# A change to a kernel

A Trainium2 kernel in raw Bass. Each change is traced through the code before it is run; then its result is given, and at the end why.

## The inputs

From the reference program:

~~~python
D_MODEL = 1024
BATCH = 1
SEQ = 512
DEPTH = 1
POOL_WINDOWS = (2, 4, 8, 16)
POOL_GROUPS = len(POOL_WINDOWS)
POOL_GROUP_W = 128
POOL_W = POOL_GROUPS * POOL_GROUP_W
N_HEADS = 8
HEAD_DIM = 64
N_KV_GROUPS = 2
HEADS_PER_GROUP = N_HEADS // N_KV_GROUPS
ATTN_W = N_HEADS * HEAD_DIM
KV_W = N_KV_GROUPS * HEAD_DIM
N_KV_SLOTS = 6
N_NSA_BRANCHES = 3
CMP_BLOCK = 32
CMP_STRIDE = 16
CMP_HIDDEN = 128
SEL_BLOCK = 64
N_SELECT = 16
WINDOW = 512
QUERY_CHUNK = 16
ROPE_THETA = 500000.0
ROT_DIM = HEAD_DIM // 4
N_MERGE = 2
D_FF = 2816
CONV_WIDTH = 3
IN_W = POOL_W + ATTN_W + N_KV_SLOTS * KV_W + N_HEADS * N_NSA_BRANCHES + N_MERGE * D_MODEL
RMS_EPS = 1e-6
NEG_INF = -1e30
SEL_FORCE = 1e9
DEPTH_2 = 2
CHUNK = 64
Q_BLOCK = 128
EPS = 1e-6
GLA_HEADS = 4
GLA_DK = 64
GLA_DV = 128
GLA_RANK = 16
GLA_TAU = 16.0
DSA_HEADS = 4
DSA_HD = 128
IDX_HEADS = 8
IDX_HD = 64
TOPK_MAX = 256
DIFF_HEADS = 4
DIFF_HD = 64
BR_W = 512
N_BRANCH = 3
N_IN = int(sum(SIZES))
F32 = jnp.float32
def setup_inputs(seed=0):
    out = dict(first_inputs(seed))
    for name, value in second_inputs(seed + 1).items():
        if name != "x":
            out[name + "_2"] = value
    return out
def setup_inputs(seed=0):
    import zlib
    import numpy as np
    out = dict(_drawn_inputs(seed))
    spreads = {}
    factors = {'q_norm_g': 8.0,
     'k_norm_g': 8.0,
     'conv_b': 8.0,
     'norm_g_2': 2.858,
     'gla_ba_2': 2.958,
     'gla_norm_g_2': 7.579,
     'dsa_qn_g_2': 8.0,
     'dsa_kn_g_2': 8.0,
     'diff_qn_g_2': 8.0,
     'diff_kn_g_2': 8.0,
     'diff_lq1_2': 3.294,
     'diff_lk1_2': 8.0,
     'diff_lk2_2': 8.0}
    for name, (base, spread) in spreads.items():
        noise = np.random.default_rng([zlib.crc32(name.encode()), seed]).standard_normal(out[name].shape)
        drawn = base * np.exp(spread * noise) if base else spread * noise
        out[name] = jnp.asarray(drawn.astype(out[name].dtype))
    for name, factor in factors.items():
        out[name] = (out[name] * factor).astype(out[name].dtype)
    return out
~~~

## The kernel

This version passes the check below. Parts that the changes do not touch are left out, as marked.

~~~python
from contextlib import ExitStack
import numpy as np
import concourse.bass as bass
from concourse import mybir
F32 = mybir.dt.float32
F32R = mybir.dt.float32r
BF16 = mybir.dt.bfloat16
I32 = mybir.dt.int32
ALU = mybir.AluOpType
ACT = mybir.ActivationFunctionType
AX = mybir.AxisListType
P = 128
S = 512
D = 1024
KT = D // P
QT = S // P
# ... lines 17 to 31 left out
STEP = 384
# ... lines 33 to 35 left out
SC_AT = (0, 128, 0, 0)
V_MIX, V_FFN, V_N2 = 0, 8, 16
# ... lines 38 to 44 left out
NVEC = 274
# ... lines 46 to 51 left out
NCST = 506
M_ID, M_TRI, M_CH, M_CMP = 0, 128, 256, 384
NMSK = 512
# ... lines 55 to 67 left out
def positions(sections):
    at, c, t = {}, 0, 0
    for name, n, per in sections:
        at[name] = (c, n, t, per)
# ... lines 72 to 87 left out
def two_block_kernel(nc, x_in, pos_in, w_in, vec_in, cst_in, msk_in, cmpw_in, small_in, out):
    with ExitStack() as ctx:
        def sb(name, shape, dt):
            return ctx.enter_context(nc.sbuf_tensor(name, shape, dt))
        def sem(name):
            return ctx.enter_context(nc.semaphore(name))
        xT = sb("xT", [P, KT, S], F32)
# ... lines 95 to 99 left out
        vec, cst, msk = sb("vec", [P, NVEC], F32), sb("cst", [P, NCST], F32), sb("msk", [P, NMSK], BF16)
        stat = sb("stat", [P, 64], F32)
        nst = sb("nst", [P, 240], F32)
        alr_f = sb("alr_f", [P, S], F32)
        pp = [ctx.enter_context(nc.psum_tensor(f"pp{i}", [P, S], F32)) for i in range(2)]
        ps = [ctx.enter_context(nc.psum_tensor(f"ps{i}", [P, S], F32)) for i in range(2)]
        pt = [ctx.enter_context(nc.psum_tensor(f"pt{i}", [P, S], F32)) for i in range(2)]
        po = [ctx.enter_context(nc.psum_tensor(f"po{i}", [P, S], F32)) for i in range(2)]
        def wv(at, *dims):
            n = int(np.prod(dims))
            v = work[:, at:at + n]
            if len(dims) == 2:
                v = v.rearrange("p (a b) -> p a b", a=dims[0])
            elif len(dims) == 3:
                v = v.rearrange("p (a b c) -> p a b c", a=dims[0], b=dims[1])
            return v
        def rv(at, *dims):
            n = int(np.prod(dims))
            v = split[:, at:at + n]
# ... lines 119 to 123 left out
        def col(c, n=1):
            return vec[:, c:c + n]
# ... lines 126 to 135 left out
        x_in_sem = [sem(f"x_in{i}") for i in range(5)]
        late_in, warm = sem("late_in"), sem("warm")
# ... lines 138 to 143 stand in the diff
        inv_ready, inv_spread, t_ready = sem("inv_ready"), sem("inv_spread"), sem("t_ready")
        h_free, nrm_hi, nrm_lo = sem("h_free"), sem("nrm_hi"), sem("nrm_lo")
# ... lines 146 to 170 left out
        u_done, state_ready, gla_o = sem("u_done"), sem("state_ready"), sem("gla_o")
        out_done = sem("out_done")
# ... lines 173 to 179 stand in the diff
        o_turned, o_sq, o_sum, o_gated = sem("o_turned"), sem("o_sq"), sem("o_sum"), sem("o_gated")
        go_out, y_scaled, gates_in = sem("go_out"), sem("y_scaled"), sem("gates_in")
# ... lines 182 to 202 left out
        def dve_conv(dve, c, slot):
            dve.wait_ge(w_hi, c + 1)
            nc.vector.tensor_tensor(wlo[:, slot, :], wraw[:, slot, :], whi[:, slot, :].bitcast(F32),
                                    ALU.subtract).then_inc(w_lo, 1)
# ... lines 207 to 310 left out
        def act_tiles(act, name, l, evacuate, only=None):
# ... lines 312 to 329 left out
        def dve_next(dve, name, l, after=None):
# ... lines 331 to 342 left out
        def squares(n, k):
            if n == 0:
                return wv(2048 + 512 * k, S)
            return wv(norm_at(n, 2), S) if k == 0 else wv(norm_at(n, k % 2), S)
# ... lines 347 to 350 left out
        def swap_tile(n):
            name, l, at = (("cmp", None, 1), ("up0", None, 3), ("iq", 0, 3), ("iq", 1, 3))[n]
            return section(name, l)[2] + at
        HALVES = slice(0, 256), slice(256, 512)
        def act_high(act, n, k):
            if k == 7:
                act.wait_ge(x_half, n)
                nc.scalar.activation(hhi[:, k, HALVES[0]], xT[:, k, HALVES[0]], ACT.Copy, scale=gain(n, k)).then_inc(xg_half, 1)
            part = HALVES[1] if k == 7 else slice(0, S)
            act.wait_ge(x_ready, KT * ((0, 0, 3, 4)[n]) + k + 1)
            nc.scalar.activation(hhi[:, k, part], xT[:, k, part], ACT.Copy, scale=gain(n, k)).then_inc(xg_hi, 1)
        def act_square(act, n, k):
            if k >= 3:
                act.wait_ge(sq_acc, 7 * n + k - 2)
            nc.scalar.activation(squares(n, k), xT[:, k, :], ACT.Square, scale=D ** -0.5).then_inc(sq_ready, 1)
            if n >= 2 and k % 4 == 3:
                act.dma_start(out[:, k - 3:k + 1, :], xT[:, k - 3:k + 1, :]).then_inc(x_kept, 16)
        def dve_last(dve, n, t, bank):
            dve.wait_ge(mm_done, t + 1)
            for half, signal in zip(HALVES, (x_half, x_ready)):
                nc.vector.tensor_tensor(xT[:, 7, half], xT[:, 7, half], bank[:, half], ALU.add).then_inc(signal, 1)
# ... lines 372 to 381 left out
        def pool_squares(pool, n):
            acc = squares(n, 0)
            for k in range(1, KT - 2):
                pool.wait_ge(sq_ready, KT * n + k + 1)
                pool.drain()
                nc.gpsimd.tensor_tensor(acc, acc, squares(n, k), ALU.add).then_inc(sq_acc, 1)
        def pe_sums(pe, n):
            if n == 0:
                pe.wait_ge(sq_two, 1)
                pe.wait_ge(const_in, 16)
            else:
                pe.wait_ge(sq_acc, 7 * (n + 1))
# ... lines 394 to 435 left out
        def act_root(act, n):
            act.wait_ge(ss_done, n + 1)
            if n < 2:
                nc.scalar.activation(squares(n, 0), ps[0][:, :], ACT.Abs_reciprocal_sqrt, bias=con(C_EPS)).then_inc(root_ready, 1)
# ... lines 440 to 484 left out
        q_tm, tm_sq = xT[:, 0:4, :], [xT[:, 4 + b, :] for b in range(2)]
        v_f, g_f = wv(6144, 4, 256), wv(7168, 4, 24)
        vc_f = wv(7296, P)
# ... lines 488 to 497 left out
        ang, kk, both, pos_f = wv(6144, 40), wv(6208, 40), wv(6272, 80), wv(6400, QT + 1)
        red, redc = both[:, 0:40], both[:, 40:80]
        rope_tmp = [xT[:, 6 + y // 2, 256 * (y % 2):256 * (y % 2) + 256] for y in range(4)]
# ... lines 501 to 506 stand in the diff
        cw2 = wv(T + 6208, 2, P)
        hidr = work[:, T + 6464:T + 6720].rearrange("p (g t n) -> p g t n", g=2, t=4)
        cp_f = work[:, T:T + 1024].rearrange("p (i g m) -> p i g m", i=4, g=2)
        ct_f = [wv(T + 512 * g, S) for g in range(2)]
        poolw = wv(T + 1024, 4, P)
        mg_f = [wv(4096 + 512 * j, S) for j in range(6)] + [wv(7424 + 512 * j, S) for j in range(2)]
        mg_f += [xT[:, j, :] for j in range(6)] + [alr_f[:, :], wv(11264, S)]
        v32 = xT[:, 6:8, :].rearrange("p a b -> p (a b)").rearrange("p (i n) -> p i n", i=QT)
# ... lines 515 to 537 left out
        z_b, cq_tm, ck_tm, z_c = xT[:, 0:4, :], xT[:, 4:8, :], wv(4096, 4, S), wv(6144, 4, S)
        o_tm, osq_f = xT[:, 4:8, :], wv(14848, S)
        p2_f = [wv(14592, P), wv(13568, 256), wv(14080, 384), wv(13568, S)]
        gate_c = [xT[:, j, :] for j in range(4)] + [wv(4096 + 512 * j, S) for j in range(4)]
        a_f, z_a, br2_f, gsq_f = wv(4096, 4, S), wv(8192, 4, S), wv(12288, 2, S), wv(13312, S)
        gate_a = [wv(6144 + 512 * j, S) for j in range(4)] + [wv(10240 + 512 * j, S) for j in range(4)]
# ... lines 544 to 550 stand in the diff
        r1 = [nst[:, 232 + 4 * b:236 + 4 * b] for b in range(2)]
        def sq_c(x):
            return wv(10240 + 512 * x, S) if x < 4 else wv(13312 + 512 * (x - 4), S)
# ... lines 554 to 569 left out
        def hid_rows(kv):
            return slice(64 * kv, 64 * kv + 2 * N_CMP)
# ... lines 572 to 621 left out
        def pe_score_pair(pe, s, i):
            t, b, w, n, at = s // 2, s % 2, P * (i + 1), 8 * s + 2 * i, SC_AT[i]
# ... lines 624 to 635 left out
        def pe_mask_pair(bank, s, rows, at_mask):
            for g in range(2):
                for i in rows:
                    at = SC_AT[i] + i * P
# ... lines 640 to 690 left out
        def pe_turn_pair(pe, s, kbs):
# ... lines 692 to 696 left out
            for g in range(2):
                if n >= 2:
                    pe.wait_ge((pt_hi, pt_lo)[g], n)
                for kb in kbs:
                    for i in range(kb, QT):
                        at = (i - kb) * P + (turn_at(kb) if len(kbs) > 1 else 0)
# ... lines 703 to 705 left out
        def act_pt_pair(act, s, kbs):
            act.wait_ge(tr_done, 8 * s + 2 * kbs[0] + len(kbs))
            for kb in kbs:
                for i in range(kb, QT):
                    at = (i - kb) * P + (turn_at(kb) if len(kbs) > 1 else 0)
                    last = nc.scalar.activation(turned(s, 0, kb, i), pt[0][:, at:at + P], ACT.Copy)
            last.then_inc(pt_hi, 2 * len(kbs))
        def dve_pt_pair(dve, s, kbs):
            dve.wait_ge(tr_done, 8 * s + 2 * kbs[0] + 2 * len(kbs))
            for kb in kbs:
                for i in range(kb, QT):
                    at = (i - kb) * P + (turn_at(kb) if len(kbs) > 1 else 0)
                    last = nc.vector.tensor_copy(turned(s, 1, kb, i), pt[1][:, at:at + P])
            last.then_inc(pt_lo, 2 * len(kbs))
        def pe_pv_pair(pe, s, kb):
# ... lines 721 to 729 left out
            for i in range(kb, QT):
                for g in range(2):
                    at = P * b + 64 * g
                    last = nc.tensor.matmul(po[g][y_rows(g), i * P:i * P + P], v32[:, kb, at:at + 64], turned(s, g, kb, i),
                                            start=(b + kb + i == 0), stop=False)
                    if kb == QT - 1:
                        last.then_inc(pv_done, 1)
# ... lines 737 to 745 stand in the diff
            act.wait_ge(tr_done, 4 * v + kb + 1)
            nc.scalar.activation(pt_r[v % 2][0][:, KOFF[kb]:KOFF[kb] + w], pt[kb % 2][:, 0:w],
                                 ACT.Copy).then_inc(pt_hi, 1)
        def dve_pt(dve, v, kb):
            w = S - P * kb
            dve.wait_ge(pt_hi, 4 * v + kb + 1)
            nc.vector.tensor_tensor(pt_r[v % 2][1][:, KOFF[kb]:KOFF[kb] + w], pt[kb % 2][:, 0:w],
# ... lines 753 to 765 left out
        def copy_to(dst, func=ACT.Copy, **kw):
            return lambda bank, n, m: nc.scalar.activation(tile(dst, n), bank[:, :], func, **kw)
        def tile(v, n):
            return v[:, n, :] if isinstance(n, int) else v[:, bass.ds(n, 1), :].rearrange("p a s -> p (a s)")
        def gated_add(dve, t0, first, gate, branch, n, par, merged_tile):
# ... lines 771 to 773 left out
            else:
                nc.vector.tensor_tensor(branch[:, par, :], gate, branch[:, par, :], ALU.mult)
                dve.drain()
                nc.vector.tensor_tensor(merged_tile, merged_tile, branch[:, par, :], ALU.add).then_inc(post, 1)
# ... lines 778 to 809 left out
        def act_out(act, name, l, dst, norm):
            c0, _, t0, _ = section(name, l)
            par0, slot0 = par_of(name, l)
            for n in range(KT):
                if n < 7:
                    act.wait_ge(mm_done, t0 + n + 1)
                    nc.scalar.activation(dst[:, n, :], pp[(par0 + n) % 2][:, :], ACT.Copy).then_inc(evac, 1)
# ... lines 817 to 822 left out
        def dve_out(dve, name, l, src, norm):
            c0, _, t0, _ = section(name, l)
            par0, slot0 = par_of(name, l)
            for n in range(KT):
# ... lines 827 to 832 left out
                if n == 7:
                    dve_last(dve, norm, t0 + n, pp[(par0 + n) % 2])
                    dve.wait_ge(sq_acc, 7 * norm + 5)
                    for x in range(KT - 2, KT):
                        dve.wait_ge(sq_ready, KT * norm + x + 1)
                        dve.drain()
                        nc.vector.tensor_tensor(squares(norm, 0), squares(norm, 0), squares(norm, x), ALU.add).then_inc(sq_acc, 1)
                    dve_conv(dve, c0 + 5, (slot0 + 3) % 2)
        def dve_add_x(dve, src, n, t):
            dve.wait_ge(evac, t + 1)
            nc.vector.tensor_tensor(tile(xT, n), tile(xT, n), tile(src, n), ALU.add).then_inc(x_ready, 1)
        def y_rows(g):
            return slice(64 * g, 64 * g + 64)
# ... lines 846 to 865 left out
        def act_tm_tile(act, name, l, n, dst, func=ACT.Copy, convert=True):
# ... lines 867 to 872 left out
            nc.scalar.activation(dst, src, func).then_inc(evac, 1)
# ... lines 874 to 898 left out
        def act_wide(act, name, l, i, dst, func=ACT.Copy):
# ... lines 900 to 903 left out
            nc.scalar.activation(dst, src, func).then_inc(evac, 1)
# ... lines 905 to 922 left out
        def act_t(act, n, dst, bank, gain):
            act.wait_ge(t_done, n + 1)
            nc.scalar.activation(dst, bank[:, :], ACT.Copy, scale=gain).then_inc(t_hi, 1)
# ... lines 926 to 968 left out
        def pe_dots(pe, l, p):
            i, hp, e = 1 + p // 4, p % 4, 24 * l + 2 * p
# ... lines 971 to 990 left out
        def dve_accumulate(dve, l, p):
            i, e = 1 + p // 4, 24 * l + 2 * p
            w, sc = P * (i + 1), sc_f[1 + p // 4]
            for g in range(2):
                hd = 2 * (p % 4) + g
# ... lines 996 to 999 left out
                else:
                    dve.drain()
                    nc.vector.scalar_tensor_tensor(out=sc, in0=r, scalar=iw_f[:, i, hd:hd + 1], in1=sc,
                                                   op0=ALU.mult, op1=ALU.add).then_inc(ix_acc, 1)
# ... lines 1004 to 1016 left out
        def pe_score_diff(pe, l, s, i):
            n, w, at = 4 * (U1 + 12 * l + 4) + 8 * s + 2 * i, P * (i + 1), SC_AT[i]
# ... lines 1019 to 1030 left out
        def act_exp_diff(act, l, s, rows):
            n = 4 * (U1 + 12 * l + 4) + 8 * s
            for g in range(2):
                act.wait_ge(mx_ready, n + bank_no(rows[0], g))
                for i in rows:
                    w, c = P * (i + 1), 2 * i + g
                    dst = p2_f[i] if g else attn(s)[:, STEP * i:STEP * i + w]
# ... lines 1038 to 1064 left out
        def dve_sums(dve, base, parts, sq, ss):
            for h in range(4):
                dve.wait_ge(ln_sq, base + h + 1)
                last = nc.vector.tensor_reduce(ss[:, parts * 4 * h:parts * 4 * h + 4 * parts],
                                               sq(h).rearrange("p (a d) -> p a d", a=4 * parts), AX.X, ALU.add)
# ... lines 1070 to 1076 left out
        def y_parts(pe, n):
            return lambda k, x: pe.wait_ge(y_lo, 4 + 4 * n + x + 1)
        def key_bank(s):
# ... lines 1080 to 1085 stand in the diff
                pe_raw(pe, 2 + l, "iq", l, j, j + 1)
            for p in range(12):
                pe_wide(pe, "bq" if p < 8 else "bk", l, p % 8, ready=h_ready(pe, 2 + l) if p in (0, 4) else None)
                if p == 0:
                    pe.wait_ge(evac, section("ikg", l)[2] + 1)
                    for i in range(QT):
                        last = nc.tensor.transpose(pt[0][:, 480 + 8 * i:488 + 8 * i], alr_f[64:72, i * P:i * P + P],
# ... lines 1093 to 1108 left out
            pe_t(pe, po[0], q_tm_l[:, 0, :])
            pe_t(pe, po[1], k_tm_l[:, 0, :])
# ... lines 1111 to 1151 left out
            for s in range(4 + 1):
                if s < 4:
                    pe.wait_ge(t_lo, tb + 2 * s + 2)
                for i in range(QT):
# ... lines 1156 to 1163 left out
                    for kb in diff_values(s, i) if s >= 1 and i > 0 else ():
# ... lines 1165 to 1168 left out
                        pe_pv_tm(pe, v0 + s - 1, s - 1, kb, po[(s - 1) % 2])
                    if s >= 1 and diff_turns(s, i):
                        pe_turn_attn(pe, l, v0 + s - 1, s - 1, diff_turns(s, i))
                    if s < 3 and i == 1:
                        if s == 2:
                            pe.wait_ge(o_turned, 4 * l + 1)
                        pe_t(pe, po[s % 2], cq_tm[:, s + 1, :])
# ... lines 1176 to 1183 left out
            pe_pv_tm(pe, v0 + 3, 3, 3, po[1])
            for p in range(4):
                pe_wide(pe, "gv", l, p)
# ... lines 1187 to 1194 stand in the diff
            for x in range(4):
                pe.wait_ge(y_scaled, 8 * l + x + 1)
                pe_t(pe, D_BANKS[x], o_tm[:, x, :])
# ... lines 1198 to 1202 left out
            for hp in range(2):
                for i in range(QT):
                    nc.tensor.matmul(po[0][:, 8 * hp + 2 * i:8 * hp + 2 * i + 2], la_f[:, i, hp * P:hp * P + P],
                                     con(C_IND, 2), start=True, stop=True)
            pe.wait_ge(la_split, l + 1)
            for y in range(2):
                for x in range(2):
                    last = nc.tensor.matmul(pt[x][:, :], sufr, la_r[y][:, 512 * x:512 * x + 512], start=(y == 0), stop=(y == 1))
            last.then_inc(suf_done, 1)
# ... lines 1212 to 1241 stand in the diff
            for x in range(4):
                pe_t_tokens(pe, D_BANKS[x], a_f, x)
# ... lines 1244 to 1249 left out
        def act_layer(act, l):
# ... lines 1251 to 1254 left out
            for half in range(2):
                nc.scalar.activation(ik_f[y_rows(half), :], pp[par0][0:64, :], ACT.Copy)
            nc.scalar.activation(alr_f[64:72, :], pp[par0][64:72, :], ACT.Copy)
            nc.scalar.activation(alr_f[0:16, :], pp[par0][96:112, :], ACT.Copy)
# ... lines 1259 to 1285 left out
            for x in range(4):
                nc.scalar.activation(xT[:, 4 + x, :], q_tm_l[:, x, :], ACT.Square).then_inc(ln_sq, 1)
# ... lines 1288 to 1291 left out
            for x in range(4):
                nc.scalar.activation(xT[:, x, :], k_tm_l[:, x, :], ACT.Square).then_inc(ln_sq, 1)
# ... lines 1294 to 1384 left out
            act.dma_start(wa2_f, small_in[:, 6 * P + 256 * l:6 * P + 256 * l + 256]).then_inc(wa2_in, 16)
# ... lines 1386 to 1392 left out
            for x in range(2):
                nc.scalar.activation(za_f[:, 2 * x:2 * x + 2, :].rearrange("p a b -> p (a b)"), pt[x][:, :], ACT.Abs)
            act_after_first(act, "gv", l)
            for x in range(4):
                act_t(act, tb + 8 + x, yr[0][:, x, :], D_BANKS[x], con(C_1ML + l))
            nc.scalar.activation(wv(4096, 4 * S), wv(4096, 4 * S), ACT.Sigmoid).then_inc(gates_in, 1)
            for i in range(2, 4):
                act_wide(act, "gv", l, i, gv_f[:, i, :])
# ... lines 1401 to 1408 left out
            for x in range(2):
                nc.scalar.activation(za_f[:, 2 * x:2 * x + 2, :].rearrange("p a b -> p (a b)"), pt[x][:, :], ACT.Exp)
            nc.scalar.activation(dec_f, po[0][:, 0:16].rearrange("p (a b) -> p a b", a=2), ACT.Exp,
# ... lines 1412 to 1414 left out
            for c in range(8 + 1):
                t, half = IN_TWO[c] if c < 8 else (0, 0)
# ... lines 1417 to 1429 stand in the diff
                if c == 5:
                    act_after_first(act, "gz", l)
# ... lines 1432 to 1438 left out
            for x in range(4):
                act_t(act, tb + 12 + x, ya[0][:, x, :], D_BANKS[x], col(V_GLA + l))
# ... lines 1441 to 1459 left out
        def act_o(act, t):
            for g in range(2):
                act.wait_ge(o_done, 2 * t + g + 1)
                nc.scalar.activation(q_f[y_rows(g), t, :], po[g][y_rows(g), :], ACT.Copy).then_inc(o_out, 1)
# ... lines 1464 to 1487 left out
        def dve_layer(dve, l):
# ... lines 1489 to 1624 left out
            dve_conv(dve, c0 + 2, slot0)
            for x in range(4):
                dve_t(dve, tb + 8 + x, [y[:, x, :] for y in yr], D_BANKS[x], con(C_1ML + l))
            dve_conv(dve, c0 + 3, (slot0 + 1) % 2)
            dve.wait_ge(g_exp, l + 1)
            for x in range(2):
                a = la_f[:, 2 * x:2 * x + 2, :].rearrange("p a b -> p (a b)")
                nc.vector.tensor_scalar(a, pt[x][:, :], 0.0, None, ALU.min)
# ... lines 1633 to 1643 left out
            nc.vector.tensor_tensor(kd_f, gk_f, za_f, ALU.mult).then_inc(kdec_ready, 1)
            dve.wait_ge(gates_in, l + 1)
# ... lines 1646 to 1667 stand in the diff
            dve.wait_ge(ln_rt, 4 * l + 4)
            inverse_root(dve, ln_inv[:, 0:16], ln_root[:, 0:16], ln_ss[:, 0:16], P)
# ... lines 1670 to 1675 left out
            for k in range(2):
                dve_conv(dve, c0 + k + 2, (slot0 + k) % 2)
            for x in range(4):
                dve_t(dve, tb + 12 + x, [y[:, x, :] for y in ya], D_BANKS[x], col(V_GLA + l))
            for k in range(2):
                dve_conv(dve, c0 + k + 4, (slot0 + k) % 2)
# ... lines 1682 to 1685 left out
            else:
                c0, _, t0, _ = section("wout2", l)
                par0, slot0 = par_of("wout2", l)
                for n in range(KT - 1):
                    if n in (0, 2):
                        dve_conv(dve, c0 + n // 2 + 2, (slot0 + n // 2) % 2)
                    dve_add_x(dve, prod_f, n, t0 + n)
                dve.wait_ge(mm_done, t0 + KT)
                for half, signal in zip(HALVES, (x_half, x_ready)):
                    nc.vector.tensor_tensor(xT[:, 7, half], xT[:, 7, half], pp[(par0 + 7) % 2][:, half],
                                            ALU.add).then_inc(signal, 1)
            if l == LAYERS - 1:
                stage_end(dve, "dve")
        def dve_gla_sum(dve, l, i):
            dve.wait_ge(o_sq, 8 * l + 4 + i + 1)
            nc.vector.tensor_reduce(ln_ss[:, 4 * i:4 * i + 4], gsq_f.rearrange("p (a d) -> p a d", a=4), AX.X,
                                    ALU.add).then_inc(o_sum, 1)
        def dve_y_dsa(dve, l, s):
            dve.wait_ge(pv_done, U1 + 8 * l + s + 1)
            nc.vector.tensor_tensor(z_b[:, s, :], po[s % 2][:, :], z_b[:, s, :], ALU.mult).then_inc(y_ready, 1)
# ... lines 1706 to 1710 left out
        def dve_o_sum(dve, l, s):
            dve.wait_ge(o_sq, 8 * l + s + 1)
            nc.vector.tensor_reduce(ln_ss[:, 4 * s:4 * s + 4], osq_f.rearrange("p (a d) -> p a d", a=QT), AX.X,
                                    ALU.add).then_inc(o_sum, 1)
        def pool_layer(pool, l):
# ... lines 1716 to 1748 left out
            for i in range(QT):
                pool.wait_ge(go_out, 8 * l + 2 * i + 2)
# ... lines 1751 to 1768 left out
        FRONT = (("w", 0, 0), ("x", 0, 1), ("w", 1, 0), ("x", 1, 2), ("w", 0, 1), ("w", 1, 1), ("x", 2, 4),
                 ("w", 0, 2), ("x", 4, 6), ("w", 0, 3), ("x", 6, 8), ("w", 1, 2), ("w", 1, 3))
        @block.tensor
        def _(pe):
# ... lines 1773 to 1817 left out
            nc.tensor.matmul(pt[1][:, 0:4], ones, lam[:, 0:4], start=True, stop=True).then_inc(lam_sum, 1)
# ... lines 1819 to 1850 left out
            pe.wait_ge(kc_out, 2)
# ... lines 1852 to 1865 left out
            nc.tensor.transpose(pt[0][:, 0:N_CMP], kc_tm[0:N_CMP, :], ident[0:N_CMP, 0:N_CMP]).then_inc(small_done, 1)
# ... lines 1867 to 1888 left out
            pe.wait_ge(kr_ready, 2)
# ... lines 1890 to 1938 left out
                      lambda x: pe.wait_ge(ff_lo, FF[r] + x + 1), late=(range(ROUNDS[r] - 2), range(ROUNDS[r] - 2, ROUNDS[r])))
            for l in range(LAYERS):
# ... lines 1941 to 1947 stand in the diff
                act.wait_ge(w_begun[c][p] if p < 3 else raw_in[c], 16)
                cols = slice(512 * p, 512 * p + 512)
# ... lines 1950 to 1952 left out
            def first_x(k):
                if k == 0:
                    act.wait_ge(gain_in, 16)
                act.wait_ge(x_in_sem[(0, 1, 2, 2, 3, 3, 4, 4)[k]], 16)
                nc.scalar.activation(hhi[:, k, :], xT[:, k, :], ACT.Copy, scale=gain(0, k)).then_inc(xg_hi, 1)
            for what, a, b in FRONT[1:]:
                if what == "w":
# ... lines 1960 to 1963 left out
            for k in (0, 4, 1, 5, 2, 6, 3, 7):
                nc.scalar.activation(squares(0, k), xT[:, k, :], ACT.Square, scale=D ** -0.5).then_inc(sq_ready, 1)
            c0, _, t0, _ = section("u")
            par0, slot0 = par_of("u", None)
            for n in range(4):
                act.wait_ge(mm_done, t0 + n + 1)
                nc.scalar.activation(u_f[:, n, :], (po[0], po[1], pp[0], pp[1])[n][:, :], ACT.Copy).then_inc(evac, 1)
# ... lines 1971 to 1991 left out
            nc.scalar.activation(lam[:, 4:8], pt[1][:, 0:4], ACT.Exp).then_inc(lam_exp, 1)
# ... lines 1993 to 2008 left out
            for n in range(QT):
                act_tm_tile(act, "ksw", None, n, k_tm[:, n, :])
                if n == 1:
                    act.wait_ge(hid_turned, 1)
                    nc.scalar.activation(hid_f[:, 0:2 * N_CMP], pt[0][:, 0:2 * N_CMP], ACT.Copy).then_inc(hid_out, 1)
# ... lines 2014 to 2019 left out
            nc.scalar.activation(kc_tm[0:N_CMP, :], pt[0][0:N_CMP, 0:P], ACT.Copy).then_inc(kc_out, 1)
            act.wait_ge(kvc_done, 2)
            nc.scalar.activation(vc_f, pt[1][:, 0:P], ACT.Copy).then_inc(kc_out, 1)
# ... lines 2023 to 2039 left out
            for b in range(2):
                act.wait_ge(tk_done, b + 1)
                nc.scalar.activation(kr[b][0], po[b][:, :], ACT.Copy, scale=col(V_KG + 1 + b)).then_inc(tk_hi, 1)
# ... lines 2043 to 2050 left out
            nc.scalar.activation(g_f.rearrange("p a b -> p (a b)"), po[0][:, 0:96], ACT.Sigmoid).then_inc(kcd_ready, 1)
# ... lines 2052 to 2064 left out
            for s in range(PAIRS + 1):
                for i in range(QT):
# ... lines 2067 to 2073 left out
                    if s == 0 and i == 3:
                        act.wait_ge(ct_done, 2)
                        for g in range(2):
                            nc.scalar.activation(ct_f[g], pt[g][:, :], ACT.Copy).then_inc(ct_out, 1)
# ... lines 2078 to 2112 left out
            for k in range(1, n):
                for m in range(4):
                    tt = 4 * k + m
                    if tt in (4, 6):
                        at = 6144 if tt == 4 else 7424
# ... lines 2118 to 2132 left out
            act.dma_start(xT[:, :, :], x_in).then_inc(x_back, 16)
# ... lines 2134 to 2214 left out
        def dve_window(dve, g, w, span=1, end=None):
            src, bufs = u_f[:, g, :], [xT[:, 4, :], xT[:, 5, :]]
            cur = {1: src, 2: bufs[0], 4: bufs[1], 16: bufs[1]}[span]
            while span < (w if end is None else end):
                dst = bufs[0] if cur is not bufs[0] else bufs[1]
# ... lines 2220 to 2232 left out
        def _(dve):
# ... lines 2234 to 2240 left out
            for what, a, b in FRONT:
                if what == "w":
# ... lines 2243 to 2245 left out
                    cols = slice(512 * b, 512 * b + 512)
                    nc.vector.tensor_tensor(wlo[:, a, cols], wraw[:, a, cols], whi[:, a, cols].bitcast(F32),
                                            ALU.subtract).then_inc(w_half if b < 3 else w_lo, 1)
# ... lines 2249 to 2266 stand in the diff
            dve_conv(dve, 3, 1)
            dve_swap(dve, 0)
# ... lines 2269 to 2277 left out
            nc.vector.tensor_scalar(kk, kk, ROUND, None, ALU.add)
            dve.drain()
            nc.vector.tensor_scalar(kk, kk, -ROUND, None, ALU.add)
            dve.drain()
            for part in (PI_HI, PI_MID, PI_LO):
                nc.vector.scalar_tensor_tensor(out=ang, in0=kk, scalar=-part, in1=ang, op0=ALU.mult, op1=ALU.add)
                dve.drain()
            nc.vector.tensor_scalar(red, ang, 3.1415925, -3.1415925, ALU.min, ALU.max)
            nc.vector.tensor_scalar(redc, ang, float(np.pi / 2), None, ALU.add)
# ... lines 2287 to 2289 left out
            nc.vector.tensor_tensor(redc, redc, kk, ALU.add)
# ... lines 2291 to 2307 left out
            for x in range(4):
                lo_g, hi_g = col(V_ROPE + ROT * x, 8), col(V_ROPE + ROT * x + 8, 8)
                for y, (table, gain) in enumerate(((cos_t, lo_g), (sin_t, hi_g), (cos_t, hi_g), (sin_t, lo_g))):
                    if x == 0 or x >= 2:
                        dst = rope_t[(0, 3, 1, 2)[x]][y]
                    else:
                        dst = rope_t[3][y]
# ... lines 2315 to 2327 left out
            for i in range(QT):
                dve.wait_ge(tm_squared, i + 1)
                nc.vector.tensor_reduce(hss[:, 8 * i:8 * i + 8], tm_sq[i % 2].rearrange("p (h d) -> p h d", d=64), AX.X,
                                        ALU.add).then_inc(tm_summed, 1)
# ... lines 2332 to 2342 left out
            for x in range(2):
                dve.wait_ge(tm_squared, 5 + x)
                nc.vector.tensor_reduce(hss[:, 32 + 8 * x:40 + 8 * x], tm_sq[x].rearrange("p (h d) -> p h d", d=64), AX.X,
                                        ALU.add).then_inc(tm_summed, 1)
            dve.wait_ge(tm_squared, 7)
            nc.vector.tensor_reduce(hss[0:N_CMP, 48:50], kc_sq[0:N_CMP, :].rearrange("p (h d) -> p h d", d=64), AX.X,
                                    ALU.add).then_inc(tm_summed, 1)
# ... lines 2350 to 2364 left out
            for b in range(2):
                dve.wait_ge(tk_hi, b + 1)
                nc.vector.scalar_tensor_tensor(out=kr[b][1], in0=po[b][:, :], scalar=col(V_KG + 1 + b),
                                               in1=kr[b][0].bitcast(F32), op0=ALU.mult,
                                               op1=ALU.subtract).then_inc(kr_ready, 1)
# ... lines 2370 to 2448 left out
            for r in range(3):
# ... lines 2450 to 2455 left out
                for k in range(ROUNDS[r]):
# ... lines 2457 to 2469 left out
                    nc.vector.scalar_tensor_tensor(out=y[:, 2:S], in0=gp[:, 0:S - 2], scalar=col(V_CONVW + ft),
                                                   in1=y[:, 2:S], op0=ALU.mult, op1=ALU.add)
                    dve.drain()
                    nc.vector.tensor_scalar(y, y, col(V_CONVB + ft), None, ALU.add).then_inc(ff_conv, 1)
# ... lines 2474 to 2479 left out
                    if r > 0 or k in (0, 1, 3, 5, 6, 7):
                        c = c0 + k + 2 if r > 0 else c0 + (4, 5, 0, 6, 0, 7, 8, 9)[k]
                        dve_conv(dve, c, c % 2)
# ... lines 2483 to 2489 left out
        def _(pool):
            nc.gpsimd.memset(stat[:, 60:61], 1.0).then_inc(warm, 1)
            for k in range(1, 4):
                pool.wait_ge(sq_ready, 2 * k + 1)
                pool.drain()
                last = nc.gpsimd.tensor_tensor(squares(0, 0), squares(0, 0), squares(0, k), ALU.add)
# ... lines 2496 to 2501 stand in the diff
            pool.wait_ge(tm_fin, 4)
            nc.gpsimd.tensor_copy(v32, v_f).then_inc(vn_in, 2)
# ... lines 2504 to 2517 left out
                                        ALU.subtract).then_inc(y_lo, 1)
            for j, x in enumerate(MW_X[0:4]):
# ... lines 2520 to 2526 stand in the diff
                    n = sum(ROUNDS[:r]) + k
                    pool.wait_ge(ff_hi, n + 1)
                    nc.gpsimd.tensor_tensor(mr[1][:, k, :], gp_f[:, k, :], mr[0][:, k, :].bitcast(F32),
                                            ALU.subtract).then_inc(ff_lo, 1)
            for l in range(LAYERS):
                pool_layer(pool, l)
# ... lines 2533 to 2544 stand in the diff
            with sp.Fori(1, CHUNKS // 2) as j:
                for k in range(2):
                    sp.wait_ge(w_lo, 2 * j + k - 1)
                    sp.dma_start(wraw[:, k, :], w_in[bass.ds(2 * j + k, 1)].rearrange("a p n -> p (a n)")
                                 ).then_inc(raw_in[k], 16)
            for k in range(3):
                sp.wait_ge(x_ready, 5 * KT + 2 * k + 2)
                sp.dma_start(out[:, 2 * k:2 * k + 2, :], xT[:, 2 * k:2 * k + 2, :]).then_inc(out_done, 16)
            sp.wait_ge(x_ready, 5 * KT + 7)
            sp.dma_start(out[:, 6, :], xT[:, 6, :]).then_inc(out_done, 16)
            sp.wait_ge(x_half, 4)
            sp.dma_start(out[:, 7, HALVES[0]], xT[:, 7, HALVES[0]]).then_inc(out_done, 16)
            sp.wait_ge(x_ready, 6 * KT)
            sp.dma_start(out[:, 7, HALVES[1]], xT[:, 7, HALVES[1]]).then_inc(out_done, 16)
            sp.wait_ge(out_done, 96)
# ... lines 2560 to 2670 left out
        seen = (end[None, :] <= p[:, None] + P * i) & (np.arange(32) < N_CMP)[None, :]
# ... lines 2672 to 2708 left out
~~~

## The check

Each version is built for the chip and then run in the instruction-level simulator with its race detector on. The run must end, and the outputs must be finite and agree with the reference within bounds. A version can fail by a data race, a semaphore race, a deadlock, NaN or inf, wrong values, a read of memory that it has not written, or a refusal by the build. The simulator fills memory that was never written with NaN and refuses most reads of bytes that still belong to an earlier tile. The race detector takes semaphore waits and drains, with what follows from them, as order. Queue order serves between TensorE's matmuls and transposes, except in the row-tile case below; on another engine it does not order a compute instruction's write after an earlier compute instruction's read, whatever the distance. It also counts as data races, when nothing orders them, two engines on one PSUM bank and 32-partition quadrant, reads included; two matmuls from different row tiles of one tiling mode into one bank and quadrant; and two Pool instructions in which different Q7 cores both read or both write the same 16 partitions, the cores being counted from each operand's start partition. A wait on an engine's compute instruction covers its earlier compute instructions. Most reads of SBUF or PSUM bytes last written under another tensor's name are refused, padding included.

## Change 1, to the kernel above

~~~diff
--- before.py
+++ after.py
@@ -138,6 +138,7 @@
         x_half, xg_half, m_lo2 = sem("x_half"), sem("xg_half"), sem("m_lo2")
         w_begun = [[sem(f"w_begun{c}{p}") for p in range(3)] for c in range(2)]
         gain_in, zeros_in, w_zero = sem("gain_in"), sem("zeros_in"), sem("w_zero")
+        vec_rest = sem("vec_rest")
         w_first, w_half, sq_two, msk_done = sem("w_first"), sem("w_half"), sem("sq_two"), sem("msk_done")
         xg_hi, xg_lo = sem("xg_hi"), sem("xg_lo")
         sq_ready, sq_acc, ss_done, root_ready = sem("sq_ready"), sem("sq_acc"), sem("ss_done"), sem("root_ready")
@@ -173,7 +174,7 @@
         tm_squared, tm_summed, tm_root, tm_fin = sem("tm_squared"), sem("tm_summed"), sem("tm_root"), sem("tm_fin")
         tq_done, tk_done, tk_hi, q_out = sem("tq_done"), sem("tk_done"), sem("tk_hi"), sem("q_out")
         small_done, g_tm_out = sem("small_done"), sem("g_tm_out")
-        kr_ready, kc_out = sem("kr_ready"), sem("kc_out")
+        kr_ready, kc_out, vz_in = sem("kr_ready"), sem("kc_out"), sem("vz_in")
         t_done, t_hi, t_lo = sem("t_done"), sem("t_hi"), sem("t_lo")
         ln_sq, ln_sum, ln_rt, ln_fin = sem("ln_sq"), sem("ln_sum"), sem("ln_rt"), sem("ln_fin")
         ix_acc, x_kept = sem("ix_acc"), sem("x_kept")
@@ -501,6 +502,8 @@
         g_fm = wv(12800, S)
         pos_t = wv(8330, QT + 1).bitcast(I32)
         T = 8448
+        def vc_z(t):
+            return alr_f[:, P * t:P * t + P] if t < 3 else wv(T + 1536, P)
         w1_f = wv(T, 32, P)
         blk_f = [wv(T + 4096 + 992 * kv, 16, 2 * N_CMP) for kv in range(2)]
         hid_f, hid_s = wv(T + 6080, 64), wv(15168, P)
@@ -544,7 +547,7 @@
         ya = [rv(7168 + 2048 * y, 4, S) for y in range(2)]
         gq_f, kd_f, za_f, la_f = wv(6144, 2, S), wv(7168, 4, 256), wv(8192, 4, 256), wv(9216, 4, 256)
         gv_f, gk_f = wv(10240, 4, S), wv(13824, 4, 256)
-        st_f = [wv(12288 + 512 * b, 2, P) for b in range(2)]
+        st_f = [wv(12288 + 256 * b, 2, P) for b in range(4)]
         la_r, sufr = [rv(4096 + 1024 * y, 1024) for y in range(2)], rv(6144, P)
         dec_f, wa2_f = wv(14848, 2, 8), wv(12288, 256)
         ln_ss, ln_root, ln_inv = nst[:, 0:64], nst[:, 104:168], nst[:, 168:232]
@@ -737,9 +740,9 @@
             if kb == QT - 1 and b == 1:
                 if t == 0:
                     pe.wait_ge(ct_out, 2)
+                    pe.wait_ge(vz_in, 1)
                 for g in range(2):
-                    rows = slice(32 * t, 32 * t + 32)
-                    nc.tensor.matmul(po[g][y_rows(g), :], vc_f[rows, 64 * g:64 * g + 64], ct_f[g][rows, :], start=False,
+                    nc.tensor.matmul(po[g][y_rows(g), :], vc_z(t)[:, 64 * g:64 * g + 64], ct_f[g], start=False,
                                      stop=True).then_inc(o_done, 1)
         def act_pt(act, v, kb):
             w = S - P * kb
@@ -1080,6 +1083,7 @@
             return po[1] if s < 2 else po[0]
         T_LAYER = 24
         D_BANKS = (po[0], po[1], ps[0], ps[1])
+        GLA_OUT = {4: (0, 1, 2, 3), 8: (4, 5, 6, 7)}
         def pe_layer(pe, l):
             pe_raw(pe, 2 + l, "ikg", l, 0, 0, 112)
             for j in range(4):
@@ -1187,8 +1191,8 @@
             pe.wait_ge(wa2_in, 16 * (l + 1))
             pe.wait_ge(pt_hi, 4 * (v0 + 4))
             for i in range(QT):
-                last = nc.tensor.matmul(pt[i // 2][:, 256 * (i % 2):256 * (i % 2) + 256], alr_f[0:17, i * P:i * P + P],
-                                        wa2_f[0:17, :], start=True, stop=True)
+                last = nc.tensor.matmul(pt[i // 2][:, 256 * (i % 2):256 * (i % 2) + 256], alr_f[:, i * P:i * P + P],
+                                        wa2_f, start=True, stop=True)
             last.then_inc(z_done, 1)
             for p in range(4, 6):
                 pe_wide(pe, "gv", l, p)
@@ -1212,30 +1216,29 @@
             pe_branch(pe, "cbr", l, lambda k: yr, lambda k, x: pe.wait_ge(t_lo, tb + 8 + x + 1))
             pe.wait_ge(kdec_ready, l + 1)
             for c in range(8 + 1):
-                if c >= 2 and c % 2 == 0:
+                if c in GLA_OUT:
                     pe.wait_ge(state_ready, 8 * l + c)
-                    if c >= 4:
-                        pe.wait_ge(go_out, 8 * l + c - 2)
-                    for hp in range(2):
-                        for past in (c - 2, c - 1):
+                    if c > 4:
+                        pe.wait_ge(go_out, 8 * l + 4)
+                    for past in GLA_OUT[c]:
+                        for hp in range(2):
                             for g in range(2):
-                                bank = D_BANKS[2 * (past % 2) + g]
-                                last = nc.tensor.matmul(bank[y_rows(past % 2), P * hp:P * hp + P],
+                                at = 256 * (past // 2 % 2) + P * hp
+                                last = nc.tensor.matmul(D_BANKS[2 * (past % 2) + g][y_rows(past % 2), at:at + P],
                                                         gq_f[y_rows(g), hp, CH * past:CH * past + CH],
-                                                        st_f[past % 2][y_rows(g), hp, :], start=True, stop=True)
-                            if hp == 1:
-                                last.then_inc(gla_o, 1)
+                                                        st_f[past % 4][y_rows(g), hp, :], start=True, stop=True)
+                        last.then_inc(gla_o, 1)
                 if c < 8:
-                    i = c // 2
-                    if c % 2 == 0:
-                        for hd in range(4):
-                            for b in range(2):
-                                rows = y_rows(b)
-                                last = nc.tensor.matmul(pt[b][y_rows(hd % 2), P * (hd // 2):P * (hd // 2) + P],
-                                                        kd_f[rows, i, 64 * hd:64 * hd + 64],
-                                                        gv_f[rows, i, P * hd:P * hd + P], start=True, stop=True)
-                                if hd == 3:
-                                    last.then_inc(u_done, 1)
+                    if c % 4 == 0:
+                        for i in range(c // 2, c // 2 + 2):
+                            for hd in range(4):
+                                for b in range(2):
+                                    rows, at = y_rows(b), 256 * (i % 2) + P * (hd // 2)
+                                    last = nc.tensor.matmul(pt[b][y_rows(hd % 2), at:at + P],
+                                                            kd_f[rows, i, 64 * hd:64 * hd + 64],
+                                                            gv_f[rows, i, P * hd:P * hd + P], start=True, stop=True)
+                                    if hd == 3:
+                                        last.then_inc(u_done, 1)
                     pe_wide(pe, "gz", l, c)
             pe_fm(pe, "agate", l, h, KT, 256, only=0)
             pe.wait_ge(y_scaled, 8 * l + 8)
@@ -1417,13 +1420,13 @@
                 if c == 1:
                     act.wait_ge(post, POST_BR(l, 2))
                     act.dma_start(xT[:, :, :], out).then_inc(x_back, 16)
-                for past in (c - 2, c - 1) if c >= 2 and c % 2 == 0 else ():
+                for past in GLA_OUT.get(c, ()):
                     i, rows = past // 2, y_rows(past % 2)
-                    act.wait_ge(gla_o, 8 * l + past + 1)
+                    act.wait_ge(gla_o, 8 * l + c)
                     for g in range(2):
                         bank = D_BANKS[2 * (past % 2) + g]
                         dst = a_f[rows, i, :].rearrange("p (h g d) -> p h g d", h=2, g=2)[:, :, g, :]
-                        last = nc.scalar.activation(dst, bank[rows, 0:256].rearrange("p (h d) -> p h d", h=2), ACT.Copy)
+                        last = nc.scalar.activation(dst, bank[rows, 256 * (i % 2):256 * (i % 2) + 256].rearrange("p (h d) -> p h d", h=2), ACT.Copy)
                     last.then_inc(go_out, 1)
                 if half == 1:
                     act_wide(act, "gz", l, t, z_a[:, t, :], ACT.Silu)
@@ -1646,22 +1649,21 @@
             dve_branch(dve, "cbr", l, 1)
             c0, slot0 = section("gz", l)[0], par_of("gz", l)[1]
             for c in range(8):
-                dve.wait_ge(u_done, 8 * l + c + 1)
-                if c >= 2:
-                    dve.wait_ge(gla_o, 8 * l + c - 1)
+                dve.wait_ge(u_done, 8 * l + c // 4 * 4 + 4)
+                if c >= 4:
+                    dve.wait_ge(gla_o, 8 * l + c - 3)
                 for hp in range(2):
-                    new = st_f[c % 2][:, hp, :]
+                    new = st_f[c % 4][:, hp, :]
+                    fresh = pt[c % 2][:, 256 * (c // 2 % 2) + P * hp:256 * (c // 2 % 2) + P * hp + P]
                     if c == 0:
-                        nc.vector.tensor_copy(new, pt[0][:, P * hp:P * hp + P])
+                        nc.vector.tensor_copy(new, fresh)
                     else:
-                        nc.vector.scalar_tensor_tensor(out=new, in0=st_f[(c - 1) % 2][:, hp, :], scalar=dec_f[:, hp, c:c + 1],
-                                                       in1=pt[c % 2][:, P * hp:P * hp + P], op0=ALU.mult, op1=ALU.add)
+                        nc.vector.scalar_tensor_tensor(out=new, in0=st_f[(c - 1) % 4][:, hp, :], scalar=dec_f[:, hp, c:c + 1],
+                                                       in1=fresh, op0=ALU.mult, op1=ALU.add)
                 dve.drain().then_inc(state_ready, 1)
-                if c == 6:
-                    dve_conv(dve, c0 + 2, slot0)
-                if c in (5, 7):
-                    dve_gla_sum(dve, l, (c - 5) // 2)
-            for i in range(2, QT):
+            dve_gla_sum(dve, l, 0)
+            dve_conv(dve, c0 + 2, slot0)
+            for i in range(1, QT):
                 dve_gla_sum(dve, l, i)
             dve.drain().then_inc(ln_sum, 1)
             dve_conv(dve, c0 + 3, (slot0 + 1) % 2)
@@ -1941,7 +1943,8 @@
                 pe_layer(pe, l)
         @block.scalar
         def _(act):
-            act.dma_start(vec[:, :], vec_in).then_inc(gain_in, 16)
+            act.dma_start(xT[:, 0:1, :], x_in[:, 0:1, :]).then_inc(x_in_sem[0], 16)
+            act.dma_start(vec[:, 0:V_FFN], vec_in[:, 0:V_FFN]).then_inc(gain_in, 16)
             act.wait_ge(warm, 1)
             nc.scalar.activation(stat[:, 61:62], stat[:, 60:61], ACT.Abs_reciprocal_sqrt)
             def first_high(c, p):
@@ -2249,18 +2252,19 @@
                 else:
                     for k in range(a, b):
                         dve_raw(dve, 0, k)
+            for k in range(5, KT):
+                dve.wait_ge(sq_ready, 2 * (k - 4) + 2)
+                dve.drain()
+                nc.vector.tensor_tensor(squares(0, 4), squares(0, 4), squares(0, k), ALU.add)
+            dve.wait_ge(sq_acc, 7)
+            dve.drain()
+            nc.vector.tensor_tensor(squares(0, 0), squares(0, 0), squares(0, 4), ALU.add).then_inc(sq_two, 1)
+            dve.wait_ge(vec_rest, 16)
             for l in range(LAYERS):
                 for x in range(2):
                     c = V_LAM + 4 * l + 2 * x
                     nc.vector.tensor_tensor(lam[:, 2 * l + x:2 * l + x + 1], col(c), col(c + 1), ALU.mult)
             dve.drain().then_inc(lam_in, 1)
-            for k in range(5, KT):
-                dve.wait_ge(sq_ready, 2 * (k - 4) + 2)
-                dve.drain()
-                nc.vector.tensor_tensor(squares(0, 4), squares(0, 4), squares(0, k), ALU.add)
-            dve.wait_ge(sq_acc, 7)
-            dve.drain()
-            nc.vector.tensor_tensor(squares(0, 0), squares(0, 0), squares(0, 4), ALU.add).then_inc(sq_two, 1)
             dve_conv(dve, 2, 0)
             dve_inverse(dve, 0)
             dve_normed(dve, 0)
@@ -2496,6 +2500,14 @@
             last.then_inc(sq_acc, 7)
             pool.wait_ge(late_in, 32)
             nc.gpsimd.tensor_copy(msk[:, :], wv(T + 2048, NMSK)).then_inc(msk_done, 1)
+            pool.wait_ge(kc_out, 2)
+            nc.gpsimd.memset(alr_f[:, 0:3 * P], 0.0)
+            nc.gpsimd.memset(vc_z(3), 0.0)
+            for t in range(4):
+                pool.drain()
+                rows = slice(32 * t, 32 * t + 32)
+                nc.gpsimd.tensor_copy(vc_z(t)[rows, :], vc_f[rows, :])
+            pool.drain().then_inc(vz_in, 1)
             pool.wait_ge(evac, section("vsw")[2] + 4)
             pool.wait_ge(q_out, 1)
             split_pool(pool, qr[0], q_f[:, 0, :]).then_inc(ring_in, 1)
@@ -2520,7 +2532,7 @@
                 pool.wait_ge(part_hi, 4 + j + 1)
                 nc.gpsimd.tensor_tensor(mw[1][:, x, :], mg_f[x], mw[0][:, x, :].bitcast(F32),
                                         ALU.subtract).then_inc(m_lo, 1)
-            nc.gpsimd.memset(alr_f[0:32, :], 1.0)
+            nc.gpsimd.memset(alr_f[:, :], 1.0)
             pool_squares(pool, 1)
             for r in range(3):
                 for k in range(ROUNDS[r]):
@@ -2533,12 +2545,13 @@
         assert len(set(stage_no.values())) == 1, stage_no
         @block.sync
         def _(sp):
-            for what, a, b in FRONT:
+            for what, a, b in FRONT[0:1] + FRONT[2:]:
                 if what == "w":
                     sp.dma_start(wraw[:, a, 512 * b:512 * b + 512], w_in[a][:, 512 * b:512 * b + 512]
                                  ).then_inc(w_begun[a][b] if b < 3 else raw_in[a], 16)
                 else:
                     sp.dma_start(xT[:, a:b, :], x_in[:, a:b, :]).then_inc(x_in_sem[(0, 1, 2, 2, 3, 3, 4, 4)[a]], 16)
+            sp.dma_start(vec[:, V_FFN:NVEC], vec_in[:, V_FFN:NVEC]).then_inc(vec_rest, 16)
             sp.dma_start(cst[:, :], cst_in).then_inc(const_in, 16)
             sp.dma_start(wv(T + 2048, NMSK), msk_in).then_inc(late_in, 16)
             sp.dma_start(pos_t, pos_in).then_inc(late_in, 16)
~~~

### Trace

1. The hunks, in order.
 - New semaphores `vec_rest` and `vz_in`.
 - `vc_z(t)`: `alr_f` columns 128t..128t+127 for t<3, and work columns 9984..10111 for t=3.
 - `st_f`: four slots of 256 columns at 12288, 12544, 12800, 13056.
 - The compressed PV matmul contracts 128 rows of `vc_z(t)` with all of `ct_f[g]`.
 - `GLA_OUT` is added.
 - The `alr_f`/`wa2_f` matmul contracts 128 rows, not 17.
 - The PE GLA loop makes `pt` products at c=0,4 and outputs at c=4,8 in `D_BANKS`.
 - The ACT copies follow `GLA_OUT`.
 - The DVE state loop uses four slots; its sums and one `dve_conv` move after it.
 - ACT loads x tile 0 and `vec[:, 0:8]`; SP loads the rest of `vec`.
 - The DVE `lam` products move behind the square sums.
 - Pool builds `vc_z` and later sets all of `alr_f` to 1.0.

2. Front loads. `FRONT[0:1] + FRONT[2:]` drops only ("x",0,1). ACT issues that load with `x_in_sem[0]` +16, so `act.wait_ge(x_in_sem[...], 16)` is still met once. The scales in `first_x` are `gain(0, k)` from V_MIX=0, columns 0..7, exactly `vec[:, 0:V_FFN]`, and `gain_in` reaches 16. Can a later `vec` reader run before `vec_rest`? DVE waits for 16 before the V_LAM columns and before `dve_conv(dve, 2, 0)`, `dve_inverse` and all later column use. ACT's printed readers of later columns, such as V_KG after `tk_done`, follow normalised projections that need DVE's later work. The printed early ACT work (squares, `u_f` copies) takes no vec column. ACT lines 1971 to 1990 are left out and cannot be checked.

3. Moved DVE sums. They wait on `sq_ready` (ACT squares after the front) and `sq_acc` 7 (Pool, fed by the same squares). Neither needs `lam_in`, so no cycle forms. Each dependent add has a drain before it. `lam_in` comes from a drain after the products.

4. Building `vc_z`. Pool waits `kc_out` 2. The increments are ACT's `kc_tm` copy, then ACT's `vc_f` copy, so `vc_f` is complete. Could the memset of 9984..10111 hit live data? `w1_f` covers 8448..12543. Its matmuls feed the hidden layer and then `kvc_done`, before `kc_out` 2, and a wait on a compute instruction covers the earlier compute instructions of that engine. `poolw` ends at 9984; `ct_f` and `cp_f` end at 9472; the mask staging starts at 10496. Named buffers leave the place free; lines 488 to 497 and 515 to 537 are left out.

5. Pool cores. The memset runs from partition 0, so core 2 writes partitions 32..47. The copy with `rows = slice(32, 64)` starts at 32, so core 0 writes them. The Trainium skill's GPSIMD reference says successive Pool instructions are no barrier between cores. `pool.drain()` stands before each of the four copies and the final drain carries `vz_in`. Every overlap is ordered. GpSimd touches only SBUF here.

6. Does Pool's wait on `kc_out` close a cycle? Its next printed products, `ring_in` and `vn_in`, serve attention. PE waits `kc_out` 2 itself before the key transposes. Nothing printed before `kc_out` needs those Pool results. No cycle closes.

7. The new PV matmul. lhsT is [128,64], rhs is [128,512], output 64 partitions by 512: legal. Rows outside 32t..32t+31 are zero in `vc_z(t)`. `ct_f[g]` is a copy of all of `pt[g]`, and the old code read its four 32-row groups over t=0..3, so all rows were already consumed as finite numbers. Zero times finite adds nothing. `vz_in` is waited at t=0 and PE order serves t=1..3.

8. Could `alr_f` be overwritten while PE still reads it? It is `mg_f[14]`, behind `mg_f[8..13]`, which lie in `xT[:, 0:6]`, holding `q_tm` earlier. `act_o` waits `o_done` for each t. The gate schedule is left out, so the exact edge cannot be quoted, but its index is near the end. The 1.0 memset follows the same waits as its old 32-row form; a gate reader spans all rows and would have conflicted with that form too.

9. `alr_f[:, ...]` against `wa2_f`. Rows 0..15 are ACT's copy, rows 64..71 the index weights, and all others are 1.0. Row 16 is the bias row. `wa2_f` is loaded by a DMA of all 128 rows of `small_in`, so every byte is written. Are rows 17..127 zero? The host packing is in left-out lines; the full-row slice is compatible with a padded array. Later ACT writes to `alr_f` stay in rows 0..15 and 64..71, so the ones persist to layer 1.

10. `pt` products. At c=0, i=0 and 1 go to columns 0..255 and 256..511. `u_done` rises by 2 per i: 4 after c=0, 8 after c=4. DVE waits 4 for c=0..3 and 8 for c=4..7. At c=4 PE first waits `state_ready` 8l+4, so DVE has drained its reads of both banks. At c=0, `kdec_ready` follows `za_f`, hence ACT's Exp and DVE's reads of `pt`. It also covers `gv_f` tile 1 if written before that Exp; tiles 2 and 3 are printed before it. Row tile b writes only bank `pt[b]`, so no cross-row-tile pair shares a bank.

11. Reading `pt`. c=2 takes `pt[0]` column 256, which is tile 1, rows b=0. c=5 takes `pt[1]` column 0, which is tile 2. c=7 takes column 256, tile 3. All match the writes.

12. State slots. c=4 overwrites `st_f[0]` after `gla_o` 8l+1, which is past 0's last matmul. c=7 waits 8l+4 before slot 3. Each state reads slot (c-1)%4 behind a drain. PE at c=4 reads slots 0..3 after state 4; at c=8, pasts 4..7 read slots 0..3 holding states 4..7. `wa2_f` shares slot 0's place, but its matmul precedes `u_done`. The slots end at 13312, where `gsq_f` begins. `br2_f` covers the same 1024 columns, and ACT passes `gla_o` 8l+8 before the agate branch.

13. Output banks. Past 0 writes banks 0,1 rows 0..63 at 0; past 1 banks 2,3 rows 64..127 at 0; past 2 and 3 the same banks at 256. Bank parity is g and so is the row tile, so no bank mixes row tiles. Each matmul is a complete start/stop group; by the Trainium skill's PSUM page, start clears bits and not data, so column 0 survives. ACT waits `gla_o` 8l+4, all four done, then reads. PE returns at c=8 after `go_out` 8l+4. The final ACT wait is 8l+8. `go_out` totals 8 per layer, matching Pool's waits 8l+2i+2.

14. Progress. PE reaches c=4 with only the evacuations of the tiles before gz needed, which are made before ACT blocks at its c=4. DVE runs states 4..7 from `u_done` 8 and `gla_o` 4. `dve_gla_sum(0)` needs the squares after `go_out` 2, available from ACT's c=4. `dve_conv(c0 + 2)` needs ACT's high half, made at c=5. If gz is two chunks (eight wides over four token tiles), that weight is first used by agate after c=8. For sums 2 and 3, PE at c=8 needs state 8, already signalled before the sums. No cycle.

15. Weighing. No printed line fails. The riskiest new access is PE's four-slot state read and its overwrite, closed by `dve.wait_ge(gla_o, 8 * l + c - 3)`. What remains open is left-out: zero padding under `wa2_f`, and the full lifetimes of `alr_f` and work column 9984. The forecast is a pass.

Verdict before the run: it passes the check (chance of passing: 80 in 100).

### Result

The version passed the check.

## Why change 1 passed

A near version failed with a data race:

~~~text
RaceCondition: Serialization hazard (Pool instruction with Q7 core 0 writing SBUF partitions 32-47 then Pool instruction with Q7 core 2 writing SBUF partitions 32-47): the earlier instruction is Pool instruction #14 and engine Pool is only synchronized with Pool instructions through #13 when the current instruction issues; two Q7 cores both reading, or both writing, the same 16 SBUF partitions at the same time can corrupt data and hang the Pool engine (seen on trn2 hardware). Make the Pool engine wait for the earlier instruction's completion before it issues the current one.
Earlier instruction:
[cut]
~~~

From that version to this one:

~~~diff
--- before.py
+++ after.py
@@ -1423,5 +1423,5 @@
                 for past in GLA_OUT.get(c, ()):
                     i, rows = past // 2, y_rows(past % 2)
-                    act.wait_ge(gla_o, 8 * l + past + 1)
+                    act.wait_ge(gla_o, 8 * l + c)
                     for g in range(2):
                         bank = D_BANKS[2 * (past % 2) + g]
@@ -1650,5 +1650,5 @@
             c0, slot0 = section("gz", l)[0], par_of("gz", l)[1]
             for c in range(8):
-                dve.wait_ge(u_done, 8 * l + c + 1)
+                dve.wait_ge(u_done, 8 * l + c // 4 * 4 + 4)
                 if c >= 4:
                     dve.wait_ge(gla_o, 8 * l + c - 3)
@@ -2502,10 +2502,11 @@
             nc.gpsimd.tensor_copy(msk[:, :], wv(T + 2048, NMSK)).then_inc(msk_done, 1)
             pool.wait_ge(kc_out, 2)
+            nc.gpsimd.memset(alr_f[:, 0:3 * P], 0.0)
+            nc.gpsimd.memset(vc_z(3), 0.0)
             for t in range(4):
-                nc.gpsimd.memset(vc_z(t), 0.0)
                 pool.drain()
                 rows = slice(32 * t, 32 * t + 32)
-                last = nc.gpsimd.tensor_copy(vc_z(t)[rows, :], vc_f[rows, :])
-            last.then_inc(vz_in, 1)
+                nc.gpsimd.tensor_copy(vc_z(t)[rows, :], vc_f[rows, :])
+            pool.drain().then_inc(vz_in, 1)
             pool.wait_ge(evac, section("vsw")[2] + 4)
             pool.wait_ge(q_out, 1)
~~~

The easiest place to break was Pool's construction of `vc_z`. A memset whose operand starts at partition 0 gives partitions 32-47 to Q7 core 2. The copy with `rows = slice(32 * t, 32 * t + 32)` at t=1 starts at partition 32, so core 0 writes them. The rule is in the check and the message: two Pool instructions in which different cores write the same 16 partitions must be ordered.

The near version put `nc.gpsimd.memset(vc_z(t), 0.0)` inside the loop, with a drain only between that memset and its copy. The copy of one trip was then followed by the next trip's memset with no drain. The message has core 0 writing 32-47, then core 2: likely the t=1 copy and the t=2 memset. The two touch different columns, so what clashes is the cores' use of the same partitions.

Here both memsets come before the loop and both start at partition 0, so each core keeps its own partitions. `pool.drain()` precedes every copy, and `pool.drain().then_inc(vz_in, 1)` follows the last. The near version also differed in its `gla_o` and `u_done` waits; the message concerns neither.

Elsewhere, DVE's `gla_o` wait of `8 * l + c - 3` protects reused state slots: 8l+1 at c=4 and 8l+4 at c=7.

The trace in hindsight. The forecast was right. Step 5 decided it: it counted cores from each operand's start and placed a drain before all four copies.

The pass settles, for the simulator, the doubts about the padding under `wa2_f` and the lifetimes of `alr_f` and of work column 9984. Steps 2, 4, 8, 9 and 14 leaned partly on left-out lines, and step 14's two gz chunks were an assumption. Step 9 did not ask what orders the widened 1.0 memset, now covering rows 64 to 71, before ACT's writes there. Pool's later `ff_lo` increments, which PE waits on in the feed-forward before the layers, likely close it. Behaviour on a chip: not run.

To carry over. When Pool instructions with different start partitions are added, work out which Q7 core reads and which writes each 16 partitions in every pair, neighbouring or not, the last instruction of one trip against the first of the next included, even where their columns differ, and find a drain or wait between the two wherever different cores both read or both write the same 16 partitions.
